# A change to a kernel

A Trainium2 kernel in Tile. Each change is traced through the code before it is run; then its result is given, and at the end why.

## The inputs

From the reference program:

~~~python
D_MODEL = 1024
BATCH = 1
SEQ = 512
DEPTH = 1
D_MIX = D_MODEL
D_RET = D_MIX // 2
D_POOL = D_MIX - D_RET
RET_HEADS = 8
RET_HEAD_DIM = D_RET // RET_HEADS
RET_CHUNK = 128
ROPE_BASE = 10000.0
POOL_WINDOWS = (2, 4, 8, 16)
POOL_GROUPS = len(POOL_WINDOWS)
POOL_GROUP_DIM = D_POOL // POOL_GROUPS
D_IN_PROJ = 4 * D_RET + D_POOL
N_EXPERTS = 32
TOP_K = 4
D_EXPERT = D_MODEL
SWIGLU_LIMIT = 7.0
SWIGLU_ALPHA = 1.702
PLE_DIM = 256
NORM_EPS = 1e-5
GN_EPS = 1e-5
CHUNK = 64
ROPE_THETA = 10000.0
RMS_EPS = 1e-6
NEG_INF = -1e30
A_HEADS = 8
A_HEAD_DIM = 64
A_WIDTH = A_HEADS * A_HEAD_DIM
IDX_HEADS = 8
IDX_DIM = 64
IDX_ROPE_DIM = 32
TOPK_MAX = 256
SPARSE_Q_BLOCK = 32
B_HEADS = 8
B_NOPE_DIM = 64
B_ROPE_DIM = 32
B_QK_DIM = B_NOPE_DIM + B_ROPE_DIM
B_V_DIM = 64
B_WIDTH = B_HEADS * B_V_DIM
Q_LORA = 384
KV_LORA = 256
DENSE_Q_BLOCK = 128
D_MIX_2 = A_WIDTH + B_WIDTH
_drawn_inputs = setup_inputs
def setup_inputs(seed=0):
    out = dict(first_inputs(seed))
    for name, value in second_inputs(seed + 1).items():
        if name != "x":
            out[name + "_2"] = value
    return out
def setup_inputs(seed=0):
    import zlib
    import numpy as np
    out = dict(_drawn_inputs(seed))
    spreads = {}
    factors = {'expert_b_gate_up': 5.548,
     'expert_b_down': 6.203,
     'norm_ple_w': 8.0,
     'norm_gain_2': 6.672,
     'a_q_norm_2': 8.0,
     'a_k_norm_2': 8.0,
     'b_q_latent_norm_2': 8.0,
     'b_kv_latent_norm_2': 8.0,
     'b_q_norm_2': 8.0,
     'b_k_norm_2': 8.0}
    for name, (base, spread) in spreads.items():
        noise = np.random.default_rng([zlib.crc32(name.encode()), seed]).standard_normal(out[name].shape)
        drawn = base * np.exp(spread * noise) if base else spread * noise
        out[name] = __import__('jax').numpy.asarray(drawn.astype(out[name].dtype))
    for name, factor in factors.items():
        out[name] = (out[name] * factor).astype(out[name].dtype)
    return out
~~~

## The kernel

This version passes the check below. Parts that the changes do not touch are left out, as marked.

~~~python
import math
from contextlib import ExitStack
import numpy as np
import concourse.bass as bass
import concourse.tile as tile
from concourse import mybir
F32 = mybir.dt.float32
F32R = mybir.dt.float32r
BF16 = mybir.dt.bfloat16
I32 = mybir.dt.int32
U32 = mybir.dt.uint32
AF = mybir.ActivationFunctionType
ALU = mybir.AluOpType
AX = mybir.AxisListType
S = 512
D = 1024
NE = 32
TOPK = 4
CAP = 96
FEW = 64
LESS = [i >= 2 and (i % 2 == 0 or i == 31) for i in range(NE)]
NT = 4
# ... lines 23 to 29 stand in the diff
DENSE = 2.0
DENSE_ON = 0.7
CHOSEN = 1.5
WARM = 10
GUESS, STEP = 2667363328, 1.58454729
ORDER = ((0, 2, 4, 6, 1, 3, 5, 7), (0, 2, 1, 3, 4, 6, 5, 7), (0, 1, 2, 3, 4, 5, 6, 7))
def const_tables():
    f32 = np.float32
    t = {}
    p = np.arange(128)
    t["ident"] = np.eye(128, dtype=f32)
    t["before"] = (p[:, None] < p[None, :]).astype(f32)
    t["ones"] = np.ones((128, 128), f32)
    t["iota"] = np.broadcast_to(p.astype(f32), (128, 128))
    inv = f32(10000.0) ** (-np.arange(32, dtype=f32) / f32(32))
# ... lines 45 to 51 stand in the diff
    t["key"] = np.broadcast_to((NE - 1 - e + np.where(e == 0, 2 ** 17, np.where(e == 1, 2 ** 16, 0))).astype(f32), (128, NE))
    ranks = np.zeros(NE, f32)
    ranks[[i for i in range(NE) if not LESS[i]] + [i for i in range(NE) if LESS[i]]] = np.arange(NE)
    t["ranks"] = np.broadcast_to(np.concatenate([ranks, ranks + NE]), (128, 2 * NE))
    t["second"] = (NE * (p[:, None] // NE)).astype(f32)
    t["caps"] = np.broadcast_to(np.where(LESS, FEW, CAP).astype(f32), (128, NE))
    lg = np.log1p(-np.power(2.0, -5.0 - np.arange(8)))
# ... lines 59 to 66 left out
    mq = np.zeros((128, NT, 4), f32)
# ... lines 68 to 72 left out
    late = ("ident", "hneg", "mq", "mk")
    cols, parts, o = {}, ([], []), [0, 0]
# ... lines 75 to 85 left out
    for gi, w in enumerate((2, 4, 8, 16)):
# ... lines 87 to 94 left out
    pos = np.arange(S, dtype=f32)
    tabs = []
    for d in (64, 32):
        half = d // 2
        fr = np.power(f32(10000.0), -np.arange(half, dtype=f32) * f32(2.0) / f32(d)).astype(f32)
        ang = (pos[:, None] * fr[None, :]).astype(f32).astype(np.float64)
        for f in (np.cos, np.sin):
# ... lines 102 to 107 stand in the diff
        self.n = 0
        self.fills = []
        self.ne = NE
    def name(self, s):
        self.n += 1
        return f"{s}_{self.n}"
    def next(self, ring):
        ring.append(ring.pop(0))
        return ring[-1]
    def wchunk(self, src, k, n, dst=None, **kw):
        return self.split(self.load(src, k, n), k, n, dst, **kw)
    def load(self, src, k, n, parts=1):
        raw = self.next(self.wr).tile([128, k, n], F32, tag="wr", name="wr")
# ... lines 121 to 123 left out
    def split(self, raw, k, n, dst=None, parts=1, after=None):
# ... lines 125 to 136 left out
    def mm3(self, out, a, b, first, last):
        mm = self.nc.tensor.matmul
        mm(out, a[0], b[0], start=first, stop=False)
        mm(out, a[1], b[0], start=False, stop=False)
        mm(out, a[0], b[1], start=False, stop=last)
# ... lines 142 to 146 left out
        nc.vector.tensor_single_scalar(i, w.bitcast(I32), 1, op=ALU.logical_shift_right)
# ... lines 148 to 167 left out
        self.nc.sync.dma_start(t, bass.AP(tensor=src.tensor, offset=src.offset, ap=[[0, 128], [1, n]]))
        return t
    def transpose4(self, src, i0=0, n=4, m=128, pool=None):
        ps = (pool or self.tr).tile([128, n, m], F32, tag="tr", name="tr")
        for j in range(n):
            self.nc.tensor.transpose(ps[:, j, :], src[0:m, (i0 + j) * 128:(i0 + j + 1) * 128], self.c["ident"][0:m, 0:m])
        return ps
# ... lines 175 to 178 left out
    def split_in(self, ps, dst, sl, which="hl"):
        dh, dl = dst
        if "h" in which:
            self.nc.scalar.activation(dh[:, :, sl], ps, AF.Copy)
        if "l" in which:
            self.nc.vector.tensor_tensor(out=dl[:, :, sl], in0=ps, in1=dh[:, :, sl].bitcast(F32), op=ALU.subtract)
# ... lines 185 to 190 left out
    def tok(self, t):
        return slice(t * 128, t * 128 + 128)
# ... lines 193 to 203 left out
        for pair in ((0, 1), (2, 3)):
            ps = {t: self.mm.tile([128, 512], F32, tag="mm", name="mm") for t in pair}
# ... lines 206 to 231 left out
    def drain(self, gen=None):
# ... lines 233 to 243 left out
        for half in res:
            ps = self.mm.tile([128, 512], F32, tag="mm", name="mm")
# ... lines 246 to 254 left out
    def rows(self, t):
        return [t[:, k, :] for k in range(t.shape[1])]
    def run(self):
        tc, nc, I = self.tc, self.nc, self.I
        with ExitStack() as g:
            self.con = g.enter_context(tc.tile_pool(name="con", bufs=1))
            self.dr = g.enter_context(tc.tile_pool(name="dr", bufs=1, space=bass.MemoryType.DRAM))
            self.h = self.con.tile([128, NT, D], F32, name="h")
            self.hn_d = self.dr.tile([S, D], F32, name="hn_d")
            self.y_d = self.dr.tile([S, D], F32, name="y_d")
            self.x2_d = self.dr.tile([S, D], F32, name="x2_d")
            wr = g.enter_context(tc.tile_pool(name="wr", bufs=2))
            wh = g.enter_context(tc.tile_pool(name="wh", bufs=2))
            with ExitStack() as a:
                wr2 = a.enter_context(tc.tile_pool(name="wr2", bufs=3))
                self.wr = [wr2, wr, wr2, wr, wr2]
                self.wh = [wh] * 2
                self.rp = a.enter_context(tc.tile_pool(name="rp", bufs=1))
                self.junk = self.rp.tile([128, D], BF16, name="junk")
                with ExitStack() as f:
# ... lines 275 to 282 stand in the diff
                self.back(f)
    def psum(self, f, name, mm, tr, **more):
        PS = bass.MemoryType.PSUM
        self.mm = f.enter_context(self.tc.tile_pool(name="mm" + name, bufs=mm, space=PS))
        self.tr = f.enter_context(self.tc.tile_pool(name="tr" + name, bufs=tr, space=PS))
    def angles(self, P):
        nc, I, c = self.nc, self.I, self.c
# ... lines 290 to 302 left out
        rem, parts = 2 * math.pi, []
        for _ in range(3):
# ... lines 305 to 321 left out
        h, half = x.shape[1], x.shape[3]
# ... lines 323 to 327 left out
    def front(self, f):
        tc, nc, I = self.tc, self.nc, self.I
        self.psum(f, "f", 4, 4)
        P = f.enter_context(tc.tile_pool(name="fs", bufs=1))
        B8 = f.enter_context(tc.tile_pool(name="f8", bufs=4))
        A = f.enter_context(tc.tile_pool(name="fp", bufs=1))
        T2 = f.enter_context(tc.tile_pool(name="f2", bufs=2))
# ... lines 335 to 338 left out
        ps = self.tr.tile([128, 512], F32, tag="tr", name="tr")
# ... lines 340 to 342 left out
        raw = {}
        xs = [T4.tile([128, D], F32, tag="t4", name="xt") for _ in range(NT)]
        gain = T4.tile([128, D], F32, tag="t4", name="g_mix")
        first, last = slice(0, 512), slice(512, D)
# ... lines 347 to 354 left out
        raw[0] = self.load(self.wsrc(w, 0, 4, 1024, 512), 4, 512, 2)
# ... lines 356 to 359 left out
        raw[4] = self.load(self.wsrc(w, 4, 4, 1024, 512), 4, 512, 2)
# ... lines 361 to 367 left out
        for half, ts in ((0, (0, 1)), (1, (0, 1)), (0, (2, 3)), (1, (2, 3))):
# ... lines 369 to 386 left out
        def rope(dst, is_k):
            def ep(t, ps):
# ... lines 389 to 393 left out
                tp = self.transpose4(flat)
# ... lines 395 to 403 left out
        self.linear(w, 1024, 512, acts, keep(v), raw=raw)
# ... lines 405 to 407 left out
        ys = []
        def retain():
            st = {}
            for n in range(1, NT):
                ps = self.tr.tile([128, 4, 128], F32, tag="tr", name="tr")
# ... lines 413 to 423 left out
            for n in range(NT):
                tl = self.tok(n)
                sc = T4.tile([128, 2, 4, 128], F32, tag="t4", name="sc")
                pss = [self.tr.tile([128, 4, 128], F32, tag="tr", name="tr") for _ in range(2)]
                for hp in range(4):
                    for par in range(2):
                        rows = slice(64 * par, 64 * par + 64)
# ... lines 431 to 434 left out
                yps = self.tr.tile([128, 8, 64], F32, tag="tr", name="tr")
# ... lines 436 to 467 left out
                ps = self.tr.tile([128, 4, 128], F32, tag="tr", name="tr")
# ... lines 469 to 481 left out
                ps = self.tr.tile([128, 512], F32, tag="tr", name="tr")
# ... lines 483 to 507 left out
        def turned(t, half):
            o = slice(512 * half, 512 * half + 512)
            yield
            ps = self.transpose4(self.h[:, t, :], 4 * half)
            nc.scalar.activation(hT[t][:, 4 * half:4 * half + 4, :], ps, AF.Copy)
            self.sumsq(self.h[:, t, o], s2[t][half])
            yield
            if half:
                nc.scalar.dma_start(self.y_d[self.tok(t), :], self.h[:, t, :])
                yield from self.router(t, hT[t], s2[t], hg[t], R)
# ... lines 518 to 533 left out
        nc, I, c, C = self.nc, self.I, self.c, self.rp
# ... lines 535 to 550 left out
    def router(self, t, hT, s2, hg, T):
# ... lines 552 to 559 left out
        lp = self.tr.tile([128, 512], F32, tag="tr", name="tr")
# ... lines 561 to 574 left out
        gs = T.tile([128, 1], F32, tag="gs", name="gs")
        nc.scalar.activation(ge, tv[:, 0:4], AF.Exp, bias=nm, accum_out=gs)
        nc.vector.reciprocal(gs, gs)
        nc.vector.tensor_scalar(ge, ge, gs, None, op0=ALU.mult)
# ... lines 579 to 588 left out
        pp = self.tr.tile([128, 512], F32, tag="tr", name="tr")
        for a in range(t + 1):
            nc.tensor.matmul(pp[:, 0:NE], bf["before" if a == t else "ones"], mask[:, a, :], start=(a == 0), stop=(a == t))
# ... lines 592 to 594 left out
    def tokens(self, cols, n):
        tok = self.c["tok"].rearrange("p (a t) -> p a t", a=2)
# ... lines 597 to 606 left out
    def slots(self, i0, n, T, late=None):
        for t3 in self.slots_by(i0, n, T, self.tr.tile([128, 512], F32, tag="tr", name="tr"), late):
            pass
        return t3
    def slots_by(self, i0, n, T, ps, late=None):
        nc, c = self.nc, self.c
        pre = "m" if late is None else "o"
        by, cols = (self.by_e, self.tcols0) if i0 == 0 and late is None else (self.by_i, self.tcols)
        for j in range(n):
            i = i0 + j
            for t in range(NT):
                at = by[:, t, 0, i:i + 1]
                oh = T.tile([128, 128], BF16, tag="oh", name="oh", bufs=10)
                if late is None:
                    k = 2 if LESS[i] else 1
                    row = self.bf["iota"][:, None, 0:128 // k].to_broadcast([128, k, 128 // k])
                    nc.vector.tensor_scalar(oh.rearrange("p (k m) -> p k m", k=k), row, at, None, op0=ALU.is_equal)
                else:
                    nc.vector.tensor_scalar(oh, c["iota"], float((FEW if LESS[i] else CAP) + CAP * late), at, op0=ALU.add, op1=ALU.is_equal)
                nc.tensor.matmul(ps[:, j * 5:j * 5 + 5], oh, cols[:, t, i, :], start=(t == 0), stop=(t == NT - 1))
            yield
        tb = T.tile([128, n, 5], F32, tag="tb", name="tb")
        nc.vector.tensor_copy(tb, ps[:, 0:n * 5].rearrange("p (e c) -> p e c", c=5))
        v = T.tile([128, n], F32, tag="sv", name="sv")
        z = T.tile([128, n], F32, tag="sz", name="sz")
        gi = T.tile([128, n], I32, tag=pre + "gi", name="gi")
        gt = T.tile([128, n], F32, tag=pre + "gt", name="gt")
        nc.vector.scalar_tensor_tensor(out=v, in0=tb[:, :, 0], scalar=16.0, in1=tb[:, :, 1], op0=ALU.mult, op1=ALU.add)
        nc.vector.tensor_scalar(z, v, 0.0, c["far"], op0=ALU.is_equal, op1=ALU.mult)
        nc.vector.scalar_tensor_tensor(out=v, in0=v, scalar=-1.0, in1=z, op0=ALU.add, op1=ALU.add)
        nc.vector.tensor_copy(gi, v)
        nc.vector.tensor_tensor(out=gt, in0=tb[:, :, 2], in1=tb[:, :, 3], op=ALU.add)
        nc.vector.tensor_tensor(out=gt, in0=gt, in1=tb[:, :, 4], op=ALU.add)
        yield gi, gt
    def arrange(self, P, T, sel):
        nc, c = self.nc, self.c
        cp = self.tr.tile([128, 512], F32, tag="tr", name="tr")
        for t in range(NT):
            nc.tensor.matmul(cp[:, 0:NE], self.bf["ones"], self.mask[:, t, :], start=(t == 0), stop=(t == NT - 1))
        key = P.tile([128, NE], F32, name="key")
        own = P.tile([128, NE], F32, name="own")
        rank = P.tile([128, 3], F32, name="rank")
        nc.vector.scalar_tensor_tensor(out=key, in0=cp[:, 0:NE], scalar=float(NE), in1=c["key"], op0=ALU.mult, op1=ALU.add)
        nc.vector.tensor_tensor(out=own, in0=key, in1=c["sel"], op=ALU.mult)
# ... lines 651 to 657 stand in the diff
        kp = self.tr.tile([128, 512], F32, tag="tr", name="tr")
        nc.tensor.matmul(kp[:, 0:NE], rank[0:NE, 0:1].to_broadcast([NE, 128]), perm[0:NE, 0:NE], start=True, stop=True)
        ki = P.tile([128, NE], I32, name="ki")
        nc.vector.tensor_copy(ki, kp[:, 0:NE])
        self.order = P.tile([128, NE], I32, name="order")
        nc.vector.tensor_scalar(self.order, ki, NE - 1, NE - 1, op0=ALU.bitwise_and, op1=ALU.bitwise_xor)
# ... lines 664 to 671 left out
        tp = self.tr.tile([128, 512], F32, tag="tr", name="tr")
        for t in range(NT):
            nc.tensor.transpose(tp[0:64, self.tok(t)], self.by_e[:, t].rearrange("p a e -> p (a e)"), c["ident"])
        bt = T.tile([128, S], F32, tag="ag", name="by_t")[0:64]
        nc.scalar.activation(bt, tp[0:64, :], AF.Copy)
        bp = self.tr.tile([128, NT, 2, NE], F32, tag="tr", name="tr")
        for t in range(NT):
            nc.tensor.matmul(bp[:, t].rearrange("p a e -> p (a e)"), bt[:, self.tok(t)], perm, start=True, stop=True)
        nc.vector.tensor_copy(self.by_i, bp)
# ... lines 681 to 699 stand in the diff
        tabs = {}
        X = {}
# ... lines 702 to 746 stand in the diff
                for n in range(2):
                    bias(n, True)
            for c0 in range(0, 8, 2):
                w = raw.pop(0) if raw else self.load(src(c0 * 128, 256).rearrange("o (k p) n -> p (o k) n", p=128), 2, 1024)
                for kk in range(2):
                    k = c0 + kk
                    hi, lo = self.next(parts)
                    if raw:
                        nc.vector.tensor_copy(hi[:, 0:1], tabs[0][1])
                    nc.scalar.activation(hi, w[:, kk], AF.Copy)
                    nc.vector.tensor_tensor(out=lo, in0=w[:, kk], in1=hi.bitcast(F32), op=ALU.subtract)
                    if few:
                        for part in (hi, lo):
                            for n in range(2):
                                nc.tensor.matmul(ps[:, n, :], pair[2][:, k, :], part[:, n * 512:n * 512 + 512],
                                                 start=k == 0 and part is hi, stop=k == 7 and part is lo)
                                if bias is not None and k == 0 and part is hi:
                                    bias(n, False)
                    else:
                        for n in range(2):
# ... lines 767 to 773 stand in the diff
                    raw = T.tile([128, 1024], F32, tag="gs", name="raw")[:, 0:512]
                    both = T.tile([128, 2, 512], F32R, tag="gs", name="both")
                    hi, lo = both[:, 0], both[:, 1]
                    nc.sync.dma_start(raw, src(k * 128, 128, n * 512, 512))
                    nc.scalar.activation(hi, raw, AF.Copy)
                    nc.vector.tensor_tensor(out=lo, in0=raw, in1=hi.bitcast(F32), op=ALU.subtract)
                    self.mm3(ps[:, n, :], (pair[0][:, k, :], pair[1][:, k, :]), (hi, lo), first and k == 0, last and k == 7)
        wgu, wdn = I["expert_w_gate_up"][0], I["expert_w_down"][0]
        def glu(gt, up):
            def clamp(g, u):
                nc.vector.tensor_scalar(gt, g, 7.0, None, op0=ALU.min)
                nc.vector.tensor_scalar(up, u, 7.0, -7.0, op0=ALU.min, op1=ALU.max)
            return (clamp, lambda: nc.scalar.activation(gt, gt, AF.Gelu_apprx_sigmoid),
                    lambda: nc.vector.scalar_tensor_tensor(out=up, in0=up, scalar=1.0, in1=gt, op0=ALU.add, op1=ALU.mult))
        def clamped(ps, half, p):
# ... lines 789 to 814 stand in the diff
            y = ys[0:m, self.n % 2, :]
            nc.scalar.activation(y, ps.rearrange("p a n -> p (a n)"), AF.Copy, scale=gate[0:m])
            for o in range(0, m, m // n):
                nc.gpsimd.indirect_dma_start(out=self.y_d[:, :], out_offset=bass.IndirectOffsetOnAxis(ap=rows[0:m // n], axis=0),
                                             in_=y[o:o + m // n], in_offset=None, bounds_check=S - 1, oob_is_err=False,
                                             compute_op=ALU.add)
        at = {}
        def expert(e):
            if e < 2:
                return bass.ds(e, 1)
# ... lines 825 to 847 stand in the diff
            gt_d = self.dr.tile([rounds, CAP, NE], F32, name="gt_d")
            most = nc.values_load(self.beyond[0:1, NE:NE + 1], min_val=0, max_val=S)
            with tc.If(most > 0):
                for r in range(rounds):
                    for e0 in range(0, NE, 8):
                        gi, gt = self.slots(e0, 8, Q, r)
                        for d, a in ((gi_d, gi), (gt_d, gt)):
                            nc.sync.dma_start(d[r, :, e0:e0 + 8], a[0:CAP])
                with tc.For_i(0, NE, 1) as i:
                    here = nc.values_load(self.beyond[0:1, bass.ds(i, 1)], min_val=0, max_val=S)
                    es = bass.ds(nc.values_load(self.order[0:1, bass.ds(i, 1)], min_val=0, max_val=NE - 1), 1)
                    for r in range(rounds):
                        with tc.If(here > CAP * r):
                            gi = T.tile([CAP, 1], I32, tag="rgi", name="ogi")
                            gt = T.tile([CAP, 1], F32, tag="rgt", name="ogt")
                            for d, a in ((gi_d, gi), (gt_d, gt)):
                                nc.sync.dma_start(a, d[r, :, bass.ds(i, 1)])
                            x = T.tile([128, 1024], F32, tag="gs", name="ox")[0:CAP]
                            nc.gpsimd.memset(x, 0.0)
# ... lines 867 to 875 stand in the diff
                                pieces(lambda a, n, b, m: wgu[es, a:a + n, half * 1024 + b:half * 1024 + b + m].rearrange("o a n -> (o a) n"),
                                       ps, xp, True, True)
                                b = ys[0:CAP, 0, :]
                                row = I["expert_b_gate_up"][0, es, cols]
                                nc.sync.dma_start(b, row.to_broadcast([CAP, 1024]))
                                nc.vector.tensor_tensor(out=b, in0=ps.rearrange("p a n -> p (a n)"), in1=b, op=ALU.add)
                                now(clamped(b.rearrange("p (a n) -> p a n", a=2), half, ap))
                            ps = self.mm.tile([CAP, 2, 512], F32, tag="mm", name="mm")
# ... lines 884 to 948 stand in the diff
        self.psum(f, "b", 3, 1)
        self.st = f.enter_context(tc.tile_pool(name="stb", bufs=3, space=PS))
        self.po = f.enter_context(tc.tile_pool(name="po", bufs=1, space=PS))
        X = f.enter_context(tc.tile_pool(name="bx", bufs=1, reuse_waits="tile"))
        pt = X.tile([128, NT, 256], F32, tag="xh0", name="pt")
        nc.sync.dma_start(pt, I["p"][0, 0].rearrange("(t p) n -> p t n", p=128))
        wp = X.tile([128, 2, 1024], F32, tag="xl0", name="wp")
# ... lines 956 to 963 left out
    def embed(self, f, xd, acts, pt, wp, wph, php, s2):
        tc, nc, I, c, h = self.tc, self.nc, self.I, self.c, self.h
        B8 = f.enter_context(tc.tile_pool(name="e8", bufs=1, reuse_waits="tile"))
        T4 = f.enter_context(tc.tile_pool(name="e4", bufs=8, reuse_waits="tile"))
        T2 = f.enter_context(tc.tile_pool(name="e2", bufs=2, reuse_waits="tile"))
# ... lines 969 to 973 left out
        def projected(pp):
# ... lines 975 to 986 left out
            for k in range(2):
                nc.vector.tensor_tensor(out=lo[k], in0=wp[:, k, :], in1=wph[:, k, :].bitcast(F32), op=ALU.subtract)
            for t in range(NT):
                sl = self.tok(t)
                for n in range(2):
                    nn = slice(512 * n, 512 * n + 512)
                    ps = self.mm.tile([128, 512], F32, tag="mm", name="mm")
                    for k in range(2):
# ... lines 995 to 1006 stand in the diff
        def gated(t, halves=(0, 1)):
            ht = h[:, t, :]
            for half in halves:
                o = slice(512 * half, 512 * half + 512)
                ps, = self.by_tile(res[half:half + 1], acts, self.tok(t))
                sg = T2.tile([128, 512], F32, tag="sg", name="sg")
# ... lines 1013 to 1015 left out
        def normed(t):
            ht = h[:, t, :]
            xn = T2.tile([128, D], F32, tag="xn", name="xn")
            nc.vector.tensor_tensor(out=xn, in0=ht, in1=g2, op=ALU.mult)
            self.turn_in(xn, xd, t, pool=self.st)
            r3 = inverse(ht, 1e-5, "s3")
            nc.vector.scalar_tensor_tensor(out=ht, in0=ht, scalar=r3, in1=gf, op0=ALU.mult, op1=ALU.mult)
            nc.sync.dma_start(self.x2_d[self.tok(t), :], ht)
            r4 = inverse(ht, 1e-6, "s4")
# ... lines 1025 to 1043 stand in the diff
                gated(t, (half,))
                if half:
                    normed(t)
    def attention(self, f, X, acts, s2):
        tc, nc, I, c = self.tc, self.nc, self.I, self.c
        P = f.enter_context(tc.tile_pool(name="bp", bufs=1, reuse_waits="tile"))
        slots = [f.enter_context(tc.tile_pool(name=f"b8{i}", bufs=1, reuse_waits="tile")) for i in range(7)]
        T2 = f.enter_context(tc.tile_pool(name="b2", bufs=2, reuse_waits="tile"))
        def big(slot, shape, name, dt=F32):
# ... lines 1053 to 1091 left out
        def ep_qi(t, ps):
# ... lines 1093 to 1097 left out
            tp = self.transpose4(o.rearrange("p h d -> p (h d)"))
# ... lines 1099 to 1102 left out
        def latent(x, n, gain, dh, dl, t):
# ... lines 1104 to 1109 left out
            tp = self.transpose4(o, 0, n // 128)
            nc.scalar.activation(dh[:, :, self.tok(t)], tp, AF.Copy)
            nc.vector.tensor_tensor(out=dl[:, :, self.tok(t)], in0=tp, in1=dh[:, :, self.tok(t)].bitcast(F32), op=ALU.subtract)
        def ep_ki(t, ps):
# ... lines 1114 to 1119 left out
            tp = self.transpose4(o.rearrange("p a d -> p (a d)"), 0, 1)
# ... lines 1121 to 1132 left out
        def choose():
            for i in TURN[1:]:
                nk = 128 * (i + 1)
                sc = T2.tile([128, 512], F32, tag="isc", name="isc", bufs=1)
                for hd in range(8):
                    rows = slice(64 * (hd % 2), 64 * (hd % 2) + 64)
                    ps = self.st.tile([128, 512], F32, tag="tr", name="tr")
# ... lines 1140 to 1162 left out
        nc.vector.tensor_copy(idr, c["ident"])
        om = self.h
        def stream(tiles):
# ... lines 1166 to 1175 left out
                    scores[g] = ps = self.st.tile([128, 512], F32, tag="tr", name="tr")
# ... lines 1177 to 1179 left out
            for g, ((i, hs, _, v, vcol, out), grp, first, last) in enumerate(groups):
# ... lines 1181 to 1195 left out
                tp = self.transpose4(e, 0, nb, pool=self.st)
# ... lines 1197 to 1252 left out
        def ep_a(dst, tabs):
            def ep(t, ps):
# ... lines 1255 to 1265 left out
                tp = self.transpose4(o.rearrange("p h d -> p (h d)"))
                nc.scalar.activation(dst[:, :, self.tok(t)], tp, AF.Copy)
            return ep
        def sparse():
            def score(dst, hd, i, nk):
                rows = slice(64 * (hd % 2), 64 * (hd % 2) + 64)
# ... lines 1272 to 1296 left out
        first = dense(0, qb0, kb0)
# ... lines 1298 to 1300 left out
        self.drain(first)
# ... lines 1302 to 1335 left out
        ps = self.tr.tile([128, 4, 128], F32, tag="tr", name="tr")
        for hd in range(4):
            self.nc.tensor.transpose(ps[0:100, hd, :], o[:, hd, :], self.c["ident"])
# ... lines 1339 to 1348 left out
    tables, cols = const_tables()
# ... lines 1350 to 1358 left out
~~~

## The check

Each version is built for the chip and then run in the instruction-level simulator with its race detector on. The run must end, and the outputs must be finite and agree with the reference within bounds. A version can fail by a data race, a semaphore race, a deadlock, NaN or inf, wrong values, a read of memory that it has not written, or a refusal by the build. The simulator fills memory that was never written with NaN and refuses most reads of bytes that still belong to an earlier tile. Tile gives a tile its slot at its first write; tiles of one tag take their slots in the order in which the code first writes them, while other ready work may be reordered; a deadlock over slots is found when the kernel is built. The race detector takes semaphore waits and drains, with what follows from them, as order. Queue order serves between TensorE's matmuls and transposes, except in the row-tile case below; on another engine it does not order a compute instruction's write after an earlier compute instruction's read, whatever the distance. It also counts as data races, when nothing orders them, two engines on one PSUM bank and 32-partition quadrant, reads included; two matmuls from different row tiles of one tiling mode into one bank and quadrant; and two Pool instructions in which different Q7 cores both read or both write the same 16 partitions, the cores being counted from each operand's start partition. A wait on an engine's compute instruction covers its earlier compute instructions. Most reads of SBUF or PSUM bytes last written under another tensor's name are refused, padding included.

## Change 1, to the kernel above

~~~diff
--- before.py
+++ after.py
@@ -23,7 +23,8 @@
 FAR = 4096.0
 NEG = 2.0 ** 100
 SENT = 3.0e38
-BATCHES = {0: 2, 2: 2, 4: 4, 8: 8, 16: 8, 24: 8}
+BATCHES = {0: 2, 2: 2, **{i: 4 for i in range(4, NE, 4)}}
+ALONE, LAG = 24, 5
 TURN = (0, 1, 3, 2)
 CHOOSE = 1.3
 CHOOSE_ON = 1.0
@@ -45,7 +46,7 @@
     t["freq"] = np.broadcast_to(inv.astype(f32), (128, 32))
     t1 = p[:, None] + 128 * np.arange(NT)[None, :] + 1
     t["tok"] = np.stack([t1 // 16, t1 % 16], axis=1).astype(f32)
-    t["sel"] = ((p[:, None] % 32 == np.arange(32)[None, :]) & (p[:, None] < 64)).astype(f32)
+    t["sel"] = (p[:, None] % 32 == np.arange(32)[None, :]).astype(f32)
     t["far"] = (FAR + 1 + p[:, None]).astype(f32)
     t["fold"] = (p[:, None] % FEW == np.arange(FEW)[None, :]).astype(f32)
     e = np.arange(NE)
@@ -102,6 +103,17 @@
             tabs.append(f(ang).astype(f32).reshape(NT, 128, half).transpose(1, 0, 2).reshape(128, -1))
     rope2 = np.ascontiguousarray(np.concatenate(tabs, axis=1))
     return {"c_small": small, "c_lasting": lasting, "c_decay": decay, "c_band": band, "c_rope2": rope2}, cols
+class Part:
+    def __init__(self, part):
+        self.part = part
+    def tile(self, *a, **kw):
+        return self.part
+class Turns:
+    def __init__(self, pools):
+        self.pools = pools
+    def tile(self, *a, **kw):
+        self.pools.append(self.pools.pop(0))
+        return self.pools[-1].tile(*a, **kw)
 class Kern:
     def __init__(self, tc, I, out, cols):
         self.tc, self.nc, self.I, self.out, self.cols = tc, tc.nc, I, out, cols
@@ -275,8 +287,7 @@
                     self.front(f)
                 with ExitStack() as f:
                     Q = f.enter_context(tc.tile_pool(name="mq", bufs=2, reuse_waits="tile"))
-                    more = [f.enter_context(tc.tile_pool(name=f"wr4{i}", bufs=1, reuse_waits="tile")) for i in range(2)]
-                    self.wr = [wr, wr2, wr, wr2, wr2] + more
+                    self.wr = [wr, wr2, wr, wr2, wr2] + [Part(self.h[:, 2 * i:2 * i + 2, :]) for i in range(2)]
                     self.moe(f, Q)
                 self.wr, self.wh = [wr], [wh]
             with ExitStack() as f:
@@ -651,7 +662,9 @@
         nc.vector.tensor_reduce(out=rank[:, 0:1], in_=own, op=ALU.add, axis=AX.X)
         nc.vector.tensor_scalar(own, key, rank[:, 0:1], None, op0=ALU.is_gt)
         nc.vector.tensor_reduce(out=rank[:, 1:2], in_=own, op=ALU.add, axis=AX.X)
-        nc.vector.tensor_scalar(sel, c["ranks"][:, 0:NE], rank[:, 1:2], None, op0=ALU.is_equal)
+        for half in range(2):
+            q = slice(64 * half, 64 * half + 64)
+            nc.vector.tensor_scalar(sel[q, half], c["ranks"][q, 0:NE], rank[q, 1:2], None, op0=ALU.is_equal)
         nc.vector.tensor_tensor(out=rank[:, 2:3], in0=rank[:, 1:2], in1=c["second"], op=ALU.add)
         perm = P.tile([64, 2 * NE], F32, name="perm")
         nc.vector.tensor_scalar(perm, c["ranks"][0:64], rank[0:64, 2:3], None, op0=ALU.is_equal)
@@ -681,19 +694,21 @@
         self.gates(self.by_i[:, :, 1], self.tcols, NE, T)
     def moe(self, f, Q):
         tc, nc, I, c = self.tc, self.nc, self.I, self.c
-        self.psum(f, "m", 3, 2)
+        self.psum(f, "m", 3, 1)
+        two = [self.tr, f.enter_context(tc.tile_pool(name="trn", bufs=1, space=bass.MemoryType.PSUM))]
+        self.tr = Turns(list(two))
         P = f.enter_context(tc.tile_pool(name="mp", bufs=1))
         T = f.enter_context(tc.tile_pool(name="mt", bufs=2))
-        sel = P.tile([128, NE], F32R, name="sel")
+        sel = P.tile([128, 2, NE], F32R, name="sel")
+        nc.gpsimd.memset(sel.bitcast(F32), 0.0)
         self.by_i = P.tile([128, NT, 2, NE], F32, name="by_i")
         self.tcols = P.tile([128, NT, NE, 5], BF16, name="tcols")
         self.tokens(self.tcols, NE)
-        bt = P.tile([128, 2 * D], F32R, name="bt")
-        nc.gpsimd.memset(bt.bitcast(F32)[64:128, :], 0.0)
+        bt = P.tile([128, D], F32R, name="bt")
         ys = P.tile([128, 2, D], F32, name="ys")
-        braw = ys.rearrange("p a n -> p (a n)")
-        for r in (0, 32):
-            nc.scalar.dma_start(braw[r:r + 32, :], I["expert_b_gate_up"][0])
+        braw = ys[:, 0, :]
+        for r in range(0, 128, NE):
+            nc.scalar.dma_start(braw[r:r + NE], I["expert_b_gate_up"][0][:, r // 64 * D:r // 64 * D + D])
         xgs = [P.tile([CAP, D], F32, name=f"xg{i}") for i in range(2)]
         for x in xgs:
             nc.gpsimd.memset(x, 0.0)
@@ -702,45 +717,73 @@
         halves = [[self.wh[0].tile([128, 2, 1024], F32R, tag=tag, name=tag) for tag in ("wh", "wl")] for _ in range(2)]
         parts = [[a[:, i] for a in pair] for i in range(2) for pair in halves]
         parts += [[P.tile([128, 1024], F32R, name=f"w{k}{i}") for k in "hl"] for i in range(2)]
-        self.at_tile, self.late = 0, []
-        def later(stages):
-            self.late += [(self.at_tile + d, fn) for d, fn in stages]
-        def now(stages):
-            for _, fn in stages:
-                fn()
-        def next_tile(n=1):
-            self.at_tile += n
-            while due := [a for a in self.late if a[0] <= self.at_tile]:
-                a = min(due, key=lambda a: a[0])
-                self.late.remove(a)
-                a[1]()
+        self.at_tile, self.jobs = 0, []
+        def job(gen, wait=0):
+            j = [self.at_tile + wait, gen]
+            self.jobs.append(j)
+            return j
+        def step_job(j):
+            try:
+                j[0] += next(j[1])
+            except StopIteration:
+                self.jobs.remove(j)
+        def next_tile():
+            self.at_tile += 1
+            while due := [j for j in self.jobs if j[0] <= self.at_tile]:
+                step_job(due[0])
+        def finish(j):
+            while any(j is k for k in self.jobs):
+                step_job(j)
+                if not two and (other := [k for k in self.jobs if k is not j]):
+                    step_job(other[0])
+        def bank():
+            while not two:
+                yield 1
+            pool = two.pop(0)
+            ps = pool.tile([128, 512], F32, tag="tr", name="tr")
+            return ps, lambda: two.append(pool)
+        def now(gen):
+            for _ in gen:
+                pass
         def tables(e, t3):
             for j in range(BATCHES[e]):
                 tabs[e + j] = [a[:, j:j + 1] for a in t3]
         def table(e):
-            ps = self.mm.tile([128, 2, 512], F32, tag="mm", name="mm")
-            gen = self.slots_by(e, BATCHES[e], Q, ps[:, 0, :])
-            later([(j, lambda: next(gen)) for j in range(BATCHES[e])] + [(BATCHES[e] + 2, lambda: tables(e, next(gen)))])
+            ps, free = yield from bank()
+            gen = self.slots_by(e, BATCHES[e], Q, ps)
+            for _ in range(BATCHES[e]):
+                next(gen)
+                yield 1
+            yield LAG
+            tables(e, next(gen))
+            free()
         def gather(e):
             m = FEW if LESS[e] else CAP
-            nc.gpsimd.indirect_dma_start(out=xgs[e % 2][0:m], out_offset=None, in_=self.hn_d[:, :],
+            nc.gpsimd.indirect_dma_start(out=xgs[LESS[e]][0:m], out_offset=None, in_=self.hn_d[:, :],
                                          in_offset=bass.IndirectOffsetOnAxis(ap=tabs[e][0][0:m], axis=0),
                                          bounds_check=S - 1, oob_is_err=False)
         def pair(m, tag):
-            t = T.tile([128, 8, 2 * m], F32R, tag=tag, name=tag)
+            t = T.tile([128, 8, 2 * m], F32R, tag=f"{tag}{m}", name=tag)
             return t[:, :, 0:m], t[:, :, m:2 * m], t
-        def turned(x, m):
-            p = pair(m, "x2")
-            tp = {}
-            def begin(j):
-                tp[j] = self.transpose4(x, 4 * j, m=m)
-            def end(j, which):
-                self.split_in(tp[j], [a[:, 4 * j:4 * j + 4] for a in p[0:2]], slice(0, m), which)
-            return p, [(1, lambda: begin(0)), (6, lambda: end(0, "h")), (7, lambda: end(0, "l")),
-                       (8, lambda: begin(1)), (13, lambda: end(1, "h")), (14, lambda: end(1, "l"))]
-        def turn(e):
-            X[e], stages = turned(xgs[e % 2], FEW if LESS[e] else CAP)
-            return stages
+        def turned(x, m, p):
+            for j in range(2):
+                ps, free = yield from bank()
+                ps = ps[:, 0:4 * m].rearrange("p (n m) -> p n m", n=4)
+                for i in range(4):
+                    nc.tensor.transpose(ps[:, i, :], x[0:m, (4 * j + i) * 128:(4 * j + i + 1) * 128], c["ident"][0:m, 0:m])
+                yield LAG
+                for which in "hl":
+                    self.split_in(ps, [a[:, 4 * j:4 * j + 4] for a in p[0:2]], slice(0, m), which)
+                    yield 1
+                free()
+        def fetch(e, wait):
+            while e not in tabs:
+                yield 1
+            gather(e)
+            yield wait
+            m = FEW if LESS[e] else CAP
+            X[e] = pair(m, "x")
+            yield from turned(xgs[LESS[e]], m, X[e])
         A = {}
         def chunks(src, ps, pair, raw=(), bias=None, few=False):
             if bias is not None and not few:
@@ -767,7 +810,7 @@
                             nn = slice(n * 512, n * 512 + 512)
                             self.mm3(ps[:, n, :], (pair[0][:, k, :], pair[1][:, k, :]), (hi[:, nn], lo[:, nn]),
                                      bias is None and k == 0, k == 7)
-                    next_tile()
+                    yield k
         def pieces(src, ps, pair, first, last):
             for k in range(8):
                 for n in range(2):
@@ -789,26 +832,43 @@
             gu = ps.rearrange("p a (m s) -> p (a m) s", s=2)
             gt, up = (T.tile([CAP, 512], F32, tag=tag, name=tag) for tag in ("ag", "au"))
             clamp, gelu, mul = glu(gt, up)
-            tp = []
-            def end(which):
-                self.split_in(tp[0], [a[:, 4 * half:4 * half + 4] for a in p[0:2]], slice(0, CAP), which)
-            return [(3, lambda: clamp(gu[:, :, 0], gu[:, :, 1])), (5, gelu), (6, mul),
-                    (6, lambda: tp.append(self.transpose4(up, m=CAP))), (11, lambda: end("h")), (12, lambda: end("l"))]
+            clamp(gu[:, :, 0], gu[:, :, 1])
+            yield 2
+            gelu()
+            yield 1
+            mul()
+            tp, free = yield from bank()
+            tp = tp[:, 0:4 * CAP].rearrange("p (n m) -> p n m", n=4)
+            for i in range(4):
+                nc.tensor.transpose(tp[:, i, :], up[:, i * 128:(i + 1) * 128], c["ident"][0:CAP, 0:CAP])
+            yield LAG
+            for which in "hl":
+                self.split_in(tp, [a[:, 4 * half:4 * half + 4] for a in p[0:2]], slice(0, CAP), which)
+                yield 1
+            free()
         def folded(ps, half, p):
             gs = T.tile([128, 2, 512], F32, tag="gs", name="gs")
+            nc.scalar.activation(gs, ps, AF.Copy)
+            yield 1
             v = gs.rearrange("p a (m s) -> p (a m) s", s=2)
+            tp, free = yield from bank()
+            tp = tp.rearrange("p (n m) -> p n m", n=8)
+            for s in range(2):
+                for b in range(4):
+                    nc.tensor.matmul(tp[:, 4 * s + b, :], v[:, b * 128:b * 128 + 128, s], c["fold"], start=True, stop=True)
+            yield LAG
             gt, up = (T.tile([128, 4, FEW], F32, tag=tag, name=tag) for tag in ("ag", "au"))
             clamp, gelu, mul = glu(gt, up)
-            tp = []
-            def fold():
-                tp.append(self.tr.tile([128, 8, FEW], F32, tag="tr", name="tr"))
-                for s in range(2):
-                    for b in range(4):
-                        nc.tensor.matmul(tp[0][:, 4 * s + b, :], v[:, b * 128:b * 128 + 128, s], c["fold"], start=True, stop=True)
-            def end(which):
+            clamp(tp[:, 0:4], tp[:, 4:8])
+            free()
+            yield 1
+            gelu()
+            yield 1
+            mul()
+            yield 1
+            for which in "hl":
                 self.split_in(up, [a[:, 4 * half:4 * half + 4] for a in p[0:2]], slice(0, FEW), which)
-            return [(4, lambda: nc.scalar.activation(gs, ps, AF.Copy)), (5, fold), (8, lambda: clamp(tp[0][:, 0:4], tp[0][:, 4:8])),
-                    (9, gelu), (10, mul), (11, lambda: end("h")), (12, lambda: end("l"))]
+                yield 1
         def scatter(ps, gate, rows, n=1):
             self.n += 1
             m = ps.shape[0]
@@ -825,23 +885,33 @@
             if e not in at:
                 at[e] = nc.values_load(self.order[0:1, e:e + 1], engines=[mybir.EngineType.SP], min_val=0, max_val=NE - 1)
             return bass.ds(at[e], 1)
-        def gate_up(e, half, raw=()):
-            m = 128 if LESS[e] else CAP
-            ps = self.mm.tile([m, 2, 512], F32, tag="mm", name="mm")
+        J = {}
+        def gate_up(e, half):
+            few = LESS[e]
+            finish(J[e, "x"])
+            ps = self.mm.tile([128 if few else CAP, 2, 512], F32, tag="mm", name="mm")
             def bias(n, first):
-                r = FEW if LESS[e] else CAP
-                nc.tensor.matmul(ps[0:r, n, :], sel[:, e:e + 1].to_broadcast([128, r]),
-                                 bt[:, half * 1024 + n * 512:half * 1024 + n * 512 + 512], start=first, stop=False)
+                r = FEW if few else CAP
+                nc.tensor.matmul(ps[0:r, n, :], sel[:, half, e:e + 1].to_broadcast([128, r]),
+                                 bt[:, n * 512:n * 512 + 512], start=first, stop=False)
             ex = expert(e)
-            chunks(lambda r, n: wgu[ex, r:r + n, half * 1024:half * 1024 + 1024], ps, X[e], raw, bias, LESS[e])
+            yield from chunks(lambda r, n: wgu[ex, r:r + n, half * 1024:half * 1024 + 1024], ps, X[e], () if few else raws, bias, few)
             if half == 0:
-                A[e] = pair(FEW if LESS[e] else CAP, "a2")
-            later((folded if LESS[e] else clamped)(ps, half, A[e]))
+                A[e] = pair(FEW if few else CAP, "a")
+            J[e, half] = job((folded if few else clamped)(ps, half, A[e]), LAG)
         def down(e):
-            ps = self.mm.tile([128 if LESS[e] else CAP, 2, 512], F32, tag="mm", name="mm")
+            few = LESS[e]
+            finish(J[e, 0])
+            ps = self.mm.tile([128 if few else CAP, 2, 512], F32, tag="mm", name="mm")
             ex = expert(e)
-            chunks(lambda r, n: wdn[ex, r:r + n, :], ps, A[e], few=LESS[e])
-            later([(4, lambda: scatter(ps, tabs[e][1], tabs[e][0], 2 if LESS[e] else 1))])
+            for k in chunks(lambda r, n: wdn[ex, r:r + n, :], ps, A[e], few=few):
+                yield
+                if k == 3:
+                    finish(J[e, 1])
+            def out():
+                scatter(ps, tabs[e][1], tabs[e][0], 2 if few else 1)
+                yield 0
+            job(out(), LAG)
         def overflow():
             rounds = -(-(S - FEW) // CAP)
             gi_d = self.dr.tile([rounds, CAP, NE], I32, name="gi_d")
@@ -867,9 +937,9 @@
                             nc.gpsimd.indirect_dma_start(out=x, out_offset=None, in_=self.hn_d[:, :],
                                                          in_offset=bass.IndirectOffsetOnAxis(ap=gi[:, 0:1], axis=0),
                                                          bounds_check=S - 1, oob_is_err=False)
-                            xp, stages = turned(x, CAP)
-                            now(stages)
-                            ap = pair(CAP, "a2")
+                            xp = pair(CAP, "x")
+                            now(turned(x, CAP, xp))
+                            ap = pair(CAP, "a")
                             for half in range(2):
                                 ps = self.mm.tile([CAP, 2, 512], F32, tag="mm", name="mm")
                                 cols = slice(half * 1024, half * 1024 + 1024)
@@ -884,65 +954,85 @@
                             pieces(lambda a, n, b, m: wdn[es, a:a + n, b:b + m].rearrange("o a n -> (o a) n"), ps, ap, True, True)
                             scatter(ps, gt, gi)
         def gated_bias():
-            bd = T.tile([128, D], F32, tag="gs", name="bd")
+            bd = T.tile([128, D], F32, tag="yb", name="bd", bufs=1)
             for r in range(0, 128, NE):
                 nc.sync.dma_start(bd[r:r + NE], I["expert_b_down"][0])
-            gT = P.tile([128, S], F32R, name="gT")
             bs = P.tile([128, D], F32R, name="bs")
-            tp = self.tr.tile([128, 512], F32, tag="tr", name="tr")
+            yield 8
+            nc.scalar.activation(bs, bd, AF.Copy)
+            nc.vector.tensor_tensor(out=bs[64:128], in0=bd[64:128], in1=bs[64:128].bitcast(F32), op=ALU.subtract)
+            rows = P.tile([128, NT], I32, name="rows")
             for t in range(NT):
-                g4 = T.tile([128, 4, NE], F32, tag="g4", name="g4")
+                g4 = T.tile([128, 4, NE], F32, tag="g4", name="g4", bufs=1)
                 nc.vector.tensor_copy(g4, self.G[:, t, None, :].to_broadcast([128, 4, NE]))
-                nc.tensor.transpose(tp[:, self.tok(t)], g4.rearrange("p a e -> p (a e)"), c["ident"])
-            def parts():
-                nc.scalar.activation(gT, tp, AF.Copy)
+                nc.vector.tensor_scalar(rows[:, t:t + 1], c["far"], 128.0 * t - FAR - 1, None, op0=ALU.add)
+                yield 1
+                tp, free = yield from bank()
+                nc.tensor.transpose(tp[:, 0:128], g4.rearrange("p a e -> p (a e)"), c["ident"])
+                yield LAG
+                gT = T.tile([128, 128], F32R, tag="gT", name="gT", bufs=1)
+                nc.scalar.activation(gT, tp[:, 0:128], AF.Copy)
+                yield 1
                 for r in (32, 96):
                     q = slice(r, r + NE)
-                    nc.vector.tensor_tensor(out=gT[q], in0=tp[q], in1=gT[q].bitcast(F32), op=ALU.subtract)
-                nc.scalar.activation(bs, bd, AF.Copy)
-                nc.vector.tensor_tensor(out=bs[64:128], in0=bd[64:128], in1=bs[64:128].bitcast(F32), op=ALU.subtract)
-            def products(t):
-                ps = self.mm.tile([128, 2, 512], F32, tag="mm", name="mm")
+                    nc.vector.tensor_tensor(out=gT[q], in0=tp[q, 0:128], in1=gT[q].bitcast(F32), op=ALU.subtract)
+                free()
+                yield 1
+                y = T.tile([128, D], F32, tag="yb", name="yb", bufs=1)
                 for n in range(2):
-                    nc.tensor.matmul(ps[:, n, :], gT[:, self.tok(t)], bs[:, n * 512:n * 512 + 512], start=True, stop=True)
-                later([(3, lambda: nc.scalar.activation(self.h[:, t, :], ps.rearrange("p a n -> p (a n)"), AF.Copy))])
-            later([(5, parts)] + [(6 + 8 * t, lambda t=t: products(t)) for t in range(NT)])
+                    ps, free = yield from bank()
+                    nc.tensor.matmul(ps, gT, bs[:, n * 512:n * 512 + 512], start=True, stop=True)
+                    yield LAG
+                    nc.scalar.activation(y[:, n * 512:n * 512 + 512], ps, AF.Copy)
+                    free()
+                nc.gpsimd.indirect_dma_start(out=self.y_d[:, :], out_offset=bass.IndirectOffsetOnAxis(ap=rows[:, t:t + 1], axis=0),
+                                             in_=y, in_offset=None, bounds_check=S - 1, oob_is_err=False, compute_op=ALU.add)
+                yield 8
         ne = self.ne
         self.gates(self.G[:, :, 0:2], self.tcols0, 2, T)
         tables(0, self.slots(0, BATCHES[0], Q))
         gather(0)
-        nc.vector.tensor_copy(bt[0:64, 0:1], tabs[0][1][0:64])
-        nc.scalar.activation(bt[0:64, :], braw[0:64, :], AF.Copy)
-        nc.vector.tensor_tensor(out=bt[32:64, :], in0=braw[32:64, :], in1=bt[32:64, :].bitcast(F32), op=ALU.subtract)
-        gather(1)
+        nc.vector.tensor_copy(bt[:, 0:1], tabs[0][1])
+        nc.scalar.activation(bt, braw, AF.Copy)
+        for r in (32, 96):
+            q = slice(r, r + NE)
+            nc.vector.tensor_tensor(out=bt[q], in0=braw[q], in1=bt[q].bitcast(F32), op=ALU.subtract)
         self.arrange(P, T, sel)
         def early(i, dst):
             nc.sync.dma_start(dst, self.wsrc(wgu[i // 8], 2 * (i % 4), 2, 1024 * (i // 4 % 2), 1024))
             return dst
         raws = [early(i, self.next(self.wr).tile([128, 2, 1024], F32, tag="wr", name="wr")) for i in range(7)]
-        raws += [early(7 + i, self.h[:, 2 * i:2 * i + 2, :]) for i in range(2)]
         overflow()
-        raws.append(early(9, ys))
-        now(turn(0))
-        for e in range(ne):
-            if e == 0:
-                table(2)
-                later(turn(1))
-            gate_up(e, 0, raws)
-            if e + 2 < ne:
-                gather(e + 2)
-            if 0 < e < ne - 1:
-                later(turn(e + 1))
-            if 0 < e < ne - 1:
-                down(e - 1)
-            if e + 3 in BATCHES:
-                table(e + 3)
-            gate_up(e, 1, raws)
-            if e == min(10, ne - 1):
-                gated_bias()
-        for e in (ne - 2, ne - 1):
-            down(e)
-        next_tile(8)
+        raws.append(early(7, ys))
+        def stream(es):
+            for e, after in zip(es, es[1:] + [None]):
+                at = es.index(e)
+                if after is not None:
+                    J[after, "x"] = job(fetch(after, 16))
+                if not LESS[e] and 4 * (at // 2) + 4 in BATCHES and at % 2 == 0:
+                    job(table(4 * (at // 2) + 4))
+                if e == 11:
+                    job(gated_bias())
+                yield from gate_up(e, 0)
+                if at and after is not None:
+                    yield from down(es[at - 1])
+                yield from gate_up(e, 1)
+            for e in es[-2:]:
+                yield from down(e)
+        X[0] = pair(CAP, "x")
+        now(turned(xgs[0], CAP, X[0]))
+        J[0, "x"] = None
+        job(table(2))
+        J[2, "x"] = job(fetch(2, 6))
+        many, few = (stream([i for i in range(ne) if LESS[i] == k]) for k in (False, True))
+        for _ in many:
+            next_tile()
+            if self.at_tile >= ALONE and next(few, 0) != 0:
+                next_tile()
+        for _ in few:
+            next_tile()
+        while self.jobs:
+            next_tile()
     def back(self, f):
         tc, nc, I, c = self.tc, self.nc, self.I, self.c
         PS = bass.MemoryType.PSUM
@@ -995,12 +1085,10 @@
                         self.mm3(ps, (ph[:, k, sl], pl[:, k, sl]), (wph[:, k, nn], lo[k][:, nn]), k == 0, k == 1)
                     self.evac(pp[:, t, nn], ps)
         def routed(t):
+            nc.sync.dma_start(h[:, t, :], self.y_d[self.tok(t), :])
+        def gather(t):
+            ht = h[:, t, :]
             y = T4.tile([128, D], F32, tag="t4", name="y")
-            nc.sync.dma_start(y, self.y_d[self.tok(t), :])
-            return y
-        def gather(t, y):
-            ht = h[:, t, :]
-            nc.vector.tensor_tensor(out=ht, in0=ht, in1=y, op=ALU.add)
             nc.vector.tensor_tensor(out=y, in0=ht, in1=gp, op=ALU.mult)
             self.turn_in(y, xd, t, pool=self.st)
             rs[t] = inverse(ht, 1e-5, "ss")
@@ -1025,19 +1113,20 @@
             nc.vector.tensor_tensor(out=s2[:, t:t + 1], in0=r3, in1=r4, op=ALU.mult)
         rs = {}
         pp = B8.tile([128, NT, D], F32, name="pp")
-        first = routed(0)
+        for t in range(NT):
+            routed(t)
         gp = self.bcast_row(B8, I["norm_ple_w"], D, "g_ple")
         projected(pp)
-        gather(0, first)
+        gather(0)
         own = [(B8.tile([128, 4, 512], F32R, name=f"plh{i}"), B8.tile([128, 4, 512], F32R, name=f"pll{i}")) for i in range(2)]
         res = self.resident(I["ple_gate_w"][0], [None, None] + own, parts=2, after=php[:, 1, 1, S - 1:S].bitcast(F32))
-        gather(1, routed(1))
+        gather(1)
         gf = self.bcast_row(B8, I["final_norm_w"], D, "g_fin")
         g2 = self.bcast_row(B8, I["norm_gain_2"], D, "g_2")
         nc.vector.tensor_tensor(out=g2, in0=g2, in1=gf, op=ALU.mult)
         for t in range(2):
             gated(t)
-            gather(t + 2, routed(t + 2))
+            gather(t + 2)
             normed(t)
         for half in range(2):
             for t in (2, 3):
~~~

### Trace

1. Hunks in order.
- `BATCHES`: {0:2, 2:2, 4:4, 8:4, ..., 28:4}; `ALONE`=24, `LAG`=5.
- `sel` constant: now set on all 128 rows.
- `Part` and `Turns`: fixed buffer, alternating pools.
- `run`: pools wr40 and wr41 give way to two halves of `self.h` in the weight ring.
- `arrange`: `sel[q, half]` written per 64 partitions.
- `moe` head: PSUM pools mm 3, tr 1, trn 1; `sel` [128,2,32]; `bt` [128,1024]; `braw` is `ys[:,0]`.
- Scheduling: jobs as generators; `bank()` over `two`; `table`, `fetch`, `turned` rewritten; `xgs[LESS[e]]`; tags x64, x96, a64, a96.
- `chunks` yields `k`; `clamped` and `folded` become generators.
- `gate_up`, `down`: `finish` on jobs. `overflow`: `now` over the generators.
- `gated_bias`: accumulates into `y_d` by DMA. Driver: streams `many` and `few`.
- `back`: `h` loaded straight from `y_d`.

2. PSUM total. mm is 3 tiles of `[.,2,512]` F32, 2 banks each, so 6; tr 1 and trn 1 make 8 banks. It fits exactly.

3. Do the halves of the gate/up bias still add up? `braw` rows 0-63 hold columns 0-1023 twice, rows 64-127 hold columns 1024-2047 twice. `bt` rows 32-63 and 96-127 become the low parts. `sel` is zeroed by `nc.gpsimd.memset(sel.bitcast(F32), 0.0)`, then half 0 is filled on partitions 0-63 and half 1 on 64-127. `rank[q, 1:2]` is valid on 64-127 because the `sel` constant now covers these rows. `bias` with `sel[:, half, e:e+1]` picks high plus low of the right half. All operands of each instruction start at 0, 64, 32 or 96 together. Correct.

4. Are the preloaded raws read in place? Seven ring entries plus `ys` give 8. `early(i)` rows are 2*(i%4), half i//4%2. Expert 0 pops 0-3 in half 0 and 4-7 in half 1, with no `down` between because `at` is 0. `few` gets `()` and starts only at tile 24, after tile 16. Sound.

5. Residual: `front` stores `h` to `y_d`; the old sum was `h` (gated bias) plus `y_d`. Now the bias is accumulated into `y_d` and `h` is loaded from it. The row index is `c["far"]` + 128t - 4097 = p + 128t, which is right.

6. Streams. `LESS` holds for 2, 4, ..., 30, 31. `many` = 0, 1, 3, 5, ..., 29; `few` = 2, 4, ..., 30, 31. Each `chunks` yields 8 times. In `many` steps: gate(0,0) 1-8, gate(0,1) 9-16, gate(1,0) 17-24, down(0) 25-32, gate(1,1) 33-40, gate(3,0) 41-48, down(1) 49-56. `few` takes one step per `many` step from step 24: gate(2,0) is few 1-8, gate(2,1) few 9-16, and gate(4,0) starts at few 17, which is `many` step 40. A yield of k=0 only skips one `next_tile`; it does not change this order.

7. Table slots. `gi = T.tile([128, n], I32, tag=pre + "gi")` and `gt` come from Q, `bufs=2`. With `late` None the tags are mgi and mgt for every batch; overflow uses ogi and ogt. Batch 0 takes one slot, batch 2 the other, so batch 4 needs one of them back. `tabs[1]` is a slice of batch 0 and is read last by scatter(1), after down(1). Batch 2 holds expert 3, whose scatter comes later still (down(3) is at `many` steps 73-80). So the first write `nc.vector.tensor_copy(gi, v)` of batch 4 must wait for scatter(1). Its code position is early: `at`=0 issues `job(table(4))` at expert 0.

8. Is waiting harmless, since other ready work may pass it? That holds only if scatter(1) needs nothing behind batch 4. gather(4) reads `tabs[4][0]`, so `xgs[1]`, the transposes and X[4] wait too. gate(4,0) has a tile of tag mm whose first write, for a `few` expert, is `nc.tensor.matmul(ps[:, n, :], pair[2][:, k, :], ...)`, since the early `bias(n, True)` is only for `not few`. This write reads X[4].

9. Order in tag mm: gate(4,0) at step 40, then gate(3,0) at 41, then down(2) at 48, then down(1) at 49. Tiles of one tag are first written in code order, so down(1)'s tile cannot be given before gate(4,0)'s first write. The chain is: batch 4's `gi` waits for scatter(1); scatter(1) for down(1)'s matmuls; these for their mm slot; that for gate(4,0)'s first write; that for X[4]; that for gather(4); that for batch 4's `gi`. It closes.

10. Could the three mm buffers avoid it? Their number does not matter, as the order of first writes alone closes the cycle. A second one appears in the one-buffer transpose pools. fetch(4) starts at few step 1 and, 16 tiles later, around `many` step 32, emits its transposes. The bank of `clamped` for (1,1) is taken after step 40. If it lands in the same pool behind turned(4)'s tile, it waits too, and A[1] feeds down(1).

11. Does the later schedule show the same? Batch 8 needs batch 2: down(3) at 73, gate(8,0) at 88. Batch 12 needs batch 4: down(7) at 121, gate(12,0) at 136. These are in the good order; only the start, with batch 0 holding expert 1, is reversed (49 against 40). The old driver emitted gather(4) and then down(1) in expert 2's trip and used X[4] afterwards, so the old wait resolved.

12. The other changes: x64 and a64 cost 8 KiB each beyond x96 and a96, and the removed wr4 pools give back 16 KiB, so growth is small. `J[0,"x"] = None` passes through `finish` at once. In `overflow` nothing holds a bank, so `now` ends.

13. Weighing: the bias, raws, residual and PSUM counts hold. The slot cycle of steps 7-9 does not depend on engine timing, and it would be met when the scheduler assigns slots, before any simulation. The forecast is a deadlock found at build.

Verdict before the run: it deadlocks (chance of passing: 6 in 100).

### Result

The version deadlocked.

~~~text
DeadlockException: Deadlock detected!
Tile g4_10161 (needed by I-10162, InstTensorCopy from kernel.py::967) is waiting for a slot of tag 'g4' (without tag= or offset=, a tile's tag is its name) of pool 'mt' (bufs=1); all of that tag's slots are held by g4_9670.
Tile gt_6730 (needed by I-6735, InstTensorTensor from kernel.py::649) is waiting for a slot of tag 'mgt' of pool 'mq' (bufs=2); all of that tag's slots are held by gt_1940, gt_6693.
Tile gi_6729 (needed by I-6734, InstTensorCopy from kernel.py::648) is waiting for a slot of tag 'mgi' of pool 'mq' (bufs=2); all of that tag's slots are held by gi_1939, gi_6692.
Tile oh_8469 (needed by I-8470, InstTensorScalarPtr from kernel.py::634) is waiting for a slot of tag 'oh' (without tag= or offset=, a tile's tag is its name) of pool 'mq' (bufs=10); all of that tag's slots are held by oh_8433, oh_8436, oh_8439, oh_8442, oh_8445, oh_8448, oh_8451, oh_8454, oh_8463, oh_8466.
Tile wr_7543 (needed by I-7544, InstDMACopy from kernel.py::134) is waiting for a slot of tag 'wr' (without tag= or offset=, a tile's tag is its name) of pool 'wr2' (bufs=3); all of that tag's slots are held by wr_7386, wr_7434, wr_7443.
Tile wr_7572 (needed by I-7573, InstDMACopy from kernel.py::134) is waiting for a slot of tag 'wr' (without tag= or offset=, a tile's tag is its name) of pool 'wr' (bufs=2); all of that tag's slots are held by wr_7394, wr_7525.
If the tiles on a line above must be live at the same time, raise bufs= for their tag or give some of them another tag.
  line 1444, in kernel: with tile.TileContext(nc) as tc:
~~~

## Trying a fix

Steps 7 to 9 found it: gi_6729 and gt_6730 are batch 4's, and gi_1939/gt_1940 and gi_6692/gt_6693 are batches 0 and 2. Batch 8 is coded at `many` step 41, before scatter(1), so four batches overlap: both tags need four slots.

~~~diff
--- before.py
+++ after.py
@@ -641,6 +641,7 @@
         v = T.tile([128, n], F32, tag="sv", name="sv")
         z = T.tile([128, n], F32, tag="sz", name="sz")
-        gi = T.tile([128, n], I32, tag=pre + "gi", name="gi")
-        gt = T.tile([128, n], F32, tag=pre + "gt", name="gt")
+        held = 4 if late is None else 2
+        gi = T.tile([128, n], I32, tag=pre + "gi", name="gi", bufs=held)
+        gt = T.tile([128, n], F32, tag=pre + "gt", name="gt", bufs=held)
         nc.vector.scalar_tensor_tensor(out=v, in0=tb[:, :, 0], scalar=16.0, in1=tb[:, :, 1], op0=ALU.mult, op1=ALU.add)
         nc.vector.tensor_scalar(z, v, 0.0, c["far"], op0=ALU.is_equal, op1=ALU.mult)
~~~

Batches 4 and 8 no longer wait for scatter(1); batch 12 comes after scatter(3), and later only three batches overlap. The extra tiles should take about 128 bytes per partition. The `mm` tag briefly wants four tiles with three slots, but the older tile's evacuation does not depend on the newcomer. The risk is a hidden fault: crowding of `au` and the transpose banks around `gated_bias`, a space total, or a race. Passing is somewhat more likely than not. Chance of passing: 64 in 100.

The patched version passed the check.

The run confirms that four slots per table tag remove the deadlock, and the crowding feared around `au` and the banks did not stop it; the patched version was not run on a chip. The patch cures the fault for the check and adds no order. It gives up a little on-chip memory and no part of the change. "both tags need four slots" counts overlap in code order; three slots were not tried, so the run does not show that four are needed.

## Why change 1 failed

The rule that decides is the check's own: a tile gets its slot at its first write, and tiles of one tag are first written in code order. `mgi` and `mgt` inherited `bufs=2` from Q. Before the change one serial order protected them: `down(1)` was issued in expert 2's trip, before expert 4's turn and matmuls.

On a chip. The build stops while the instructions are being ordered, so no program exists and nothing reaches a chip.

The trace in hindsight. Steps 6 to 9 decided it, and their counts hold: gate(4,0) at 40 and `down(1)` at 49, with batch 0 still holding expert 1. Step 9's closing link through tag `mm` follows from the order rule but is not in the message, which names `wr`; the weight ring is likely a further link. Step 10's pool collision stays conditional. Step 11's later order compares down and gate positions for two slots, which no run tested past the start. The patched version shows that more table slots alone remove the deadlock, so the bias, raws, residual and PSUM banks pass the check too.

To carry over. When a change reorders work, for instance by interleaving two streams, count for each tag how many tiles are live at once in code order. Where they outnumber the slots, check that nothing which the last reader of the oldest tile needs waits for the new tile, also through the order of first writes in another tag.
